# A change to a kernel

A Trainium2 kernel in raw Bass. Each change is traced through the code before it is run; then its result is given, and at the end why.

## The inputs

From the reference program:

~~~python
D_MODEL = 1024
BATCH = 1
SEQ = 256
DEPTH = 2
DEC_BATCH = 8
DEC_SEQ = 4
PAST_LEN = 1024
PAGE_SIZE = 128
N_EVEN = (DEPTH + 1) // 2
N_ODD = DEPTH // 2
D_FF = 2816
EPS = 1e-6
H_A = 8
DH_A = 64
H_IDX = 16
D_IDX = 64
TOPK_MAX = 256
IDX_Q_BLOCK = 64
H_B = 8
DH_B = 64
R_DECAY = 64
R_AAA = 64
R_GATE = 128
D_B_IN = 3 * H_B * DH_B + R_DECAY + R_AAA + R_GATE
LNX_EPS = 64e-5
H_C = 4
DK_C = 64
DV_C = 128
ROPE_BASE = 10000.0
H_D = 4
DK_D = 64
DV_D = 128
CONV_W = 4
CHUNK = 64
D_AB_IN = 3 * H_A * DH_A + H_IDX * D_IDX + D_IDX + H_IDX + D_B_IN
D_AB_OUT = H_A * DH_A + H_B * DH_B
D_CD_IN = 2 * H_C * DK_C + 2 * H_C * DV_C + 2 * H_D * DK_D + 2 * H_D * DV_D + 2 * H_D
D_CD_OUT = H_C * DV_C + H_D * DV_D
kernel_name = 'hybrid_dsa_rwkv7_retnet_mlstm_step'
F32 = jnp.float32
~~~

The reference program's inputs, by name, type and shape:

~~~text
x_prompt: float32 [1, 256, 1024]
x_sample: float32 [8, 4, 1024]
cache_k: float32 [1, 80, 128, 8, 64]
cache_v: float32 [1, 80, 128, 8, 64]
cache_kidx: float32 [1, 80, 128, 64]
state_rwkv: float32 [1, 8, 8, 64, 64]
state_shift: float32 [1, 8, 1792]
state_ret: float32 [1, 8, 4, 64, 128]
state_mlstm_C: float32 [1, 8, 4, 128, 64]
state_mlstm_n: float32 [1, 8, 4, 64]
state_mlstm_m: float32 [1, 8, 4]
state_conv: float32 [1, 8, 3, 512]
page_table: int32 [8, 8]
norm_g: float32 [2, 6, 1024]
ffn_wg: float32 [2, 2, 1024, 2816]
ffn_wu: float32 [2, 2, 1024, 2816]
ffn_wd: float32 [2, 2, 2816, 1024]
ab_w_in: float32 [1, 1024, 4432]
ab_w_out: float32 [1, 1024, 1024]
kidx_g: float32 [1, 64]
rwkv_mu: float32 [1, 1792]
rwkv_w0: float32 [1, 512]
rwkv_w2: float32 [1, 64, 512]
rwkv_a0: float32 [1, 512]
rwkv_a2: float32 [1, 64, 512]
rwkv_g2: float32 [1, 128, 512]
rwkv_kk: float32 [1, 512]
rwkv_ka: float32 [1, 512]
rwkv_rk: float32 [1, 8, 64]
rwkv_lnx_g: float32 [1, 512]
rwkv_lnx_b: float32 [1, 512]
cd_w_in: float32 [1, 1024, 3080]
cd_w_out: float32 [1, 1024, 1024]
ret_gn: float32 [1, 4, 128]
conv_w: float32 [1, 4, 512]
conv_b: float32 [1, 512]
mlstm_if_b: float32 [1, 2, 4]
mlstm_gn: float32 [1, 4, 128]
~~~

## The kernel

This version passes the check below. Parts that the changes do not touch are left out, as marked.

~~~python
from collections import namedtuple
from contextlib import ExitStack
import numpy as np
import concourse.bass as bass
from concourse import mybir
F32 = mybir.dt.float32
I32 = mybir.dt.int32
ALU = mybir.AluOpType
ACT = mybir.ActivationFunctionType
AX_X = mybir.AxisListType.X
P = 128
D_MODEL, D_FF = 1024, 2816
# ... lines 13 to 71 left out
        psum = ctx.enter_context(nc.psum_tensor("psum", [P, 8, BANK], F32))
# ... lines 73 to 134 left out
def act_mask(act, hi, a):
    return act.activation(hi, a, ACT.Copy)
# ... lines 137 to 189 left out
class Pre:
# ... lines 191 to 196 left out
    def act_high(self, act, n):
        c = self.c
        act.activation(c.xhi[:, n], c.x[:, n], ACT.Copy, scale=c.gains[:, self.gain, n:n + 1]).then_inc(c.xhi_made, 1)
    def act_square(self, act, n0, n1):
        act.activation(self.sq[:, n0:n1], self.c.x[:, n0:n1], ACT.Square).then_inc(self.c.x_sq, n1 - n0)
    def act_sd(self, act, bank):
        c = self.c
        act.wait_ge(c.pre_sum, self.nth + 1)
        act.activation(self.sd[:, :], bank[:, 0:NT], ACT.Sqrt, scale=1.0 / D_MODEL,
# ... lines 206 to 211 left out
    def dve_rstd(self, dve):
        c = self.c
        dve.wait_ge(c.pre_sd, self.nth + 1)
        c.link(dve, "dve", dve.reciprocal(c.rstd[:, :], self.sd[:, :]))
# ... lines 216 to 232 left out
class Tail:
# ... lines 234 to 262 left out
    def warm(self, act):
        act.activation(self.sd[:, 0:1], self.c.eps[:, 0:1], ACT.Sqrt)
    def act(self, act, bank):
        c = self.c
        f2 = 1.0 / (self.factor * self.factor)
        act.wait_ge(c.post_sum, self.done + 1)
        act.activation(self.sd[:, :], bank[:, 0:QT], ACT.Sqrt, scale=f2 / D_MODEL,
                       bias=c.eps[:, 0:1] if f2 == 1 else c.eps[:, 1:2]).then_inc(c.post_sd, 1)
# ... lines 271 to 277 left out
    def dve(self, dve):
        c = self.c
        dve.wait_ge(c.post_sd, self.done + 1)
        dve.reciprocal(self.rpost[:, :], self.sd[:, :]).then_inc(c.post_inverse, 1)
# ... lines 282 to 372 left out
def ffn_stage(c, f, pre, next_gain, prefetch):
# ... lines 374 to 444 left out
    def scalar(act):
# ... lines 446 to 451 left out
        for n in range(KT):
# ... lines 453 to 455 left out
            act.activation(y2[:, n % 2], c.banks[4 + n % 2][:, 0:NT], ACT.Square).then_inc(y_squared, 1)
            act.activation(yg[:, n], c.banks[4 + n % 2][:, 0:NT], ACT.Copy, scale=c.gains[:, gain, n:n + 1]).then_inc(y_done, 1)
# ... lines 458 to 537 left out
        for half in range(2):
# ... lines 539 to 588 left out
        mm = pe.matmul(c.banks[7][0:n, i:i + 1], c.rstd[0:1, t0:t0 + n], c.ones[0:1, 0:1], start=True, stop=True)
    mm.then_inc(rt_sum, 1)
CH = 5
L = 64
NP_ = CH * L
HP = 4
# ... lines 595 to 597 left out
Recurrence = namedtuple("Recurrence", (
    "first_loads", "lora_loads", "zeros", "restricted_keys", "sample_decays", "mixing", "last_tokens", "rates_taken", "rows_load", "last_loads", "stores", "inputs", "chunks", "decay_inputs", "lora_out", "decays", "chunks_out",
    "decay_products", "key_squares", "rate_products", "key_norms", "value_products", "chunk_products"))
def recurrence(c, z, ymix, ymix_lo, idx, A, par, zlast, shared, pages, small, out):
    nc = c.nc
    S = {}
    for n in ("mix_loaded", "rows_loaded", "par_loaded", "state_loaded", "shift_ready", "mixed", "lora_in", "lora_sum", "lora_out", "ld_done", "w_done",
              "kk_sq", "kk_sum", "kk_max", "root_done", "inverse_done", "kk_all", "ar_done", "bk_done", "prod_done", "sv_done",
              "act_grp", "act_out", "dve_grp", "dve_out", "pw_sum", "pw_out", "pwt_sum", "pwt_out", "x_sum", "x_out",
              "rhs_sum", "rhs_out", "sa_sum", "sa_out", "y_sum", "y_out", "st_sum", "st_out",
              "i0_sum", "i0_out", "ub_done", "ss_sum", "ss_out", "mean_sum", "yc_done", "yc_sq", "var_all", "var_used", "ss_add", "zeroed"):
        S[n] = c.stage_sem(n + "_rk")
    mu = par[:, 0:14]
    w0, a0, kkw, ka, rk, lng, lnb, omka = (par[:, 14 + 4 * j:18 + 4 * j] for j in range(8))
# ... lines 612 to 620 left out
    f1, f2, f3 = (shared[:, i * HP * NT:(i + 1) * HP * NT].rearrange("p (h t) -> p h t", h=HP) for i in range(3))
    rows8 = shared[0:8, 3 * HP * NT:3 * HP * NT + NT]
    spare = c.ring[:, :].rearrange("p s a k m -> p (s a k m)")
    AR = spare[:, 2 * HP * NP_:4 * HP * NP_].rearrange("p (a h n) -> p a h n", a=2, h=HP)
    BK = spare[:, 0:2 * HP * NP_].rearrange("p (h c a l) -> p h c a l", h=HP, c=CH, a=2)
    BKt = spare[:, 4 * HP * NP_:4 * HP * NP_ + CH * HP * P].rearrange("p (c h n) -> p c h n", c=CH, h=HP)
    G = c.down[:, :].rearrange("p s k m -> p (s k m)")[:, 0:CH * 2 * HP * P].rearrange("p (c q h n) -> p c q h n", c=CH, q=2, h=HP)
    MATS = CH * HP * L
    spare = idx.keys[:, :].rearrange("p b n -> p (b n)")
    PW, PWT = ([spare[:, o:o + MATS].rearrange("p (m l) -> p m l", l=L) for o in os] for os in ((0, MATS), (2 * MATS, 3 * MATS)))
    U = spare[:, 4 * MATS:6 * MATS].rearrange("p (c q h l) -> p c q h l", c=CH, q=2, h=HP)
# ... lines 632 to 643 left out
    AKV = spare[:, NB * HP * L:NB * HP * L + MATS].rearrange("p (c h l) -> p c h l", c=CH, h=HP)
    ST = small[:, 0:2 * HP * L].rearrange("p (a h l) -> p a h l", a=2, h=HP)
    B = c.banks
# ... lines 647 to 649 left out
    def half(q):
        return slice(q * 64, q * 64 + 64)
    def bc(ap, shape):
        return ap.to_broadcast(shape)
    def first_loads(pool):
        pool.wait_ge(A["wi_done"], 1)
        pool.wait_ge(A["ip_rel"], 16)
        for dst, src in ((par[:, 0:14 + 7 * HP], "rk_par"), (shiftT, "shiftT"), (seg[:, :], "seg"), (pair_cols, "pair_cols"), (bmask, "bmask"),
                         (id2, "id2"), (amask, "amask"), (gmask, "gmask")):
            pool.dma_start(dst, c.ins[src]).then_inc(S["mix_loaded"], 16)
    def lora_loads(pool):
        pool.wait_ge(A["mp_done"], 1)
        pool.dma_start(wa2, c.ins["wa2"]).then_inc(S["mix_loaded"], 16)
    def zeros(pool):
        pool.wait_ge(A["kv_used"], NB + 3)
        pool.memset(AR[:, :, :, NT:NP_], 0.0).then_inc(S["zeroed"], 1)
        pool.memset(BK[:, :, 4, :, NS:L], 0.0).then_inc(S["zeroed"], 1)
        pool.wait_ge(A["kv_used"], NB + 4)
        pool.memset(U[:, :, :, :, :], 0.0).then_inc(S["zeroed"], 1)
    def restricted_keys(pool):
        pool.wait_ge(S["x_out"], N_POWERS)
        for h in range(HP):
            pool.tensor_tensor(BKb[:, h], BKt[:, 4, h].rearrange("p (a n) -> p a n", a=1).to_broadcast([P, NB, P]),
                               bmask.rearrange("p (b a) -> p b a", a=1).to_broadcast([P, NB, P]), ALU.mult).then_inc(S["ub_done"], 1)
    def sample_decays(pool):
        for h in range(HP):
            pool.wait_ge(S["ss_add"], h + 1)
# ... lines 677 to 683 stand in the diff
        def step(out_, in0, in1, op):
            nonlocal n
            if n:
                pool.wait_ge(S["mixed"], n)
            pool.tensor_tensor(out_, in0, in1, op).then_inc(S["mixed"], 1)
            n += 1
        def rates(j0, j1, w):
            return mu[:, j0:j1].rearrange("p (j a) -> p j a", a=1).to_broadcast([P, j1 - j0, w])
        d = shared[:, 0:2 * (TP - 1)].rearrange("p (j t) -> p j t", j=2)
        for j in range(0, 14, 2):
            pair = zz[:, j:j + 2]
            step(d, pair[:, :, 0:TP - 1], pair[:, :, 1:TP], ALU.subtract)
            step(d, d, rates(j, j + 2, TP - 1), ALU.mult)
            step(pair[:, :, 1:TP], pair[:, :, 1:TP], d, ALU.add)
# ... lines 698 to 716 left out
    def stores(sp):
# ... lines 718 to 721 left out
        sp.wait_ge(S["st_out"], 4)
# ... lines 723 to 732 left out
    def inputs(dve, ln):
# ... lines 734 to 736 left out
        for h in range(HP):
            dve.tensor_scalar(f1[:, h], k[:, h], kkw[:, h:h + 1], None, ALU.mult).then_inc(S["kk_sq"], 1)
        dve.wait_ge(S["lora_out"], HP)
# ... lines 740 to 742 left out
        ln(last)
        dve.tensor_tensor(e3, e2, e1, ALU.subtract).then_inc(S["kk_max"], 1)
        dve.wait_ge(S["lora_out"], 2 * HP)
        for h in range(HP):
            last = dve.tensor_scalar(f3[:, h], av[:, h], ka[:, h:h + 1], omka[:, h:h + 1], ALU.mult, ALU.add)
        ln(last)
        ln(dve.tensor_tensor(k, k, f3[:, :, :], ALU.mult))
        dve.wait_ge(S["kk_sum"], 1)
        dve.tensor_scalar(rows8, B[1][0:8, 0:NT], 1e-24, None, ALU.max).then_inc(S["kk_max"], 1)
        def scaled(slot_of, a):
            for q in range(2):
                for c0, c1, n in ((0, 4, L), (4, 5, NS)):
                    cols = slice(c0 * L, c0 * L + (c1 - c0) * n)
                    last = dve.tensor_tensor(BK[half(q), :, c0:c1, slot_of(q), 0:n],
# ... lines 757 to 768 stand in the diff
        ln(last)
        dve.scalar_tensor_tensor(AR[:, 0, :, 0:NT], f1[:, :, :], -1.0, e3, ALU.mult, ALU.mult).then_inc(S["ar_done"], 1)
        ln(dve.tensor_tensor(f2[:, :, :], f1[:, :, :], av[:, :, :], ALU.mult))
        scaled(lambda q: q, f2).then_inc(S["bk_done"], 1)
        dve.wait_ge(S["bk_done"], 1)
        for h in range(HP):
            dve.scalar_tensor_tensor(e2[:, h], r[:, h], rk[:, h:h + 1], k[:, h], ALU.mult, ALU.mult).then_inc(S["prod_done"], 1)
    def chunks(dve, ln):
        for c_ in range(CH):
            var = 0 if c_ < 4 else 1
# ... lines 779 to 791 stand in the diff
            for c_ in range(CH):
                last = dve.tensor_tensor(X[half(q), c_ * HP:c_ * HP + HP], G[half(q), c_, q, :, 0:L],
                                         bc(id2[half(q), :].rearrange("p (a n) -> p a n", a=1), [64, HP, L]), ALU.add)
        last.then_inc(S["x_out"], 1)
        dve.wait_ge(S["x_out"], 1)
        n = 0
        for it in range(1, 6):
            for g, (m0, m1) in enumerate(GROUPS[it > 1]):
                n += 1
                dve.wait_ge(S["x_sum"], n)
                w = (m1 - m0) * L
                dve.tensor_tensor(X[:, m0:m1], X[:, m0:m1], B[6 + n % 2][:, 0:w].rearrange("p (m n) -> p m n", n=L), ALU.add).then_inc(S["x_out"], 1)
            if it == 2:
                dve.wait_ge(A["kv_used"], NB + 5)
# ... lines 806 to 811 left out
        for h in range(HP):
            last = dve.tensor_tensor(f1[:, h], B[h][:, 0:NT], v[:, h], ALU.mult)
            last.then_inc(S["sv_done"], 1)
        ln(dve.memset(RS[:, :, :], 0.0))
        dve.wait_ge(S["act_out"], 3 * CH)
        dve.tensor_copy(RHS[:, :, :], AKV[:, 0]).then_inc(S["rhs_out"], 1)
        def state(c_):
# ... lines 819 to 821 left out
            if c_ == 0:
                dve.tensor_tensor(ST[:, 0], ps, wc, ALU.mult).then_inc(S["st_out"], 1)
            else:
                dve.wait_ge(S["st_out"], c_)
                ln(dve.tensor_tensor(STt[:, :, :], ps, ST[:, (c_ - 1) % 2], ALU.add))
                dve.tensor_tensor(ST[:, c_ % 2], STt[:, :, :], wc, ALU.mult).then_inc(S["st_out"], 1)
        def right_side(c_):
            dve.wait_ge(S["rhs_sum"], c_ + 1)
            dve.tensor_tensor(RHS[:, :, :], AKV[:, c_], B[0][:, 0:256].rearrange("p (h n) -> p h n", h=HP), ALU.add).then_inc(S["rhs_out"], 1)
        def gated_bonus(h):
            dve.scalar_tensor_tensor(f1[:, h], f1[:, h], lnb[:, h:h + 1], Gt[:, h], ALU.add, ALU.mult)
        state(0)
        dve.wait_ge(S["rhs_sum"], 1)
        for q in range(2):
            lo = slice(q * 64, q * 64 + NS)
            last = dve.tensor_tensor(RS[lo], AKV[lo, 4], B[4][lo, 0:256].rearrange("p (h n) -> p h n", h=HP), ALU.add)
# ... lines 838 to 840 left out
        dve.wait_ge(S["lora_out"], 4 * HP)
# ... lines 842 to 866 left out
        dve.wait_ge(S["root_done"], 2)
        dve.reciprocal(rows8, rows8).then_inc(S["inverse_done"], 1)
        sample_state(2)
        split_pair(c, dve, out.first, 1)
        for h in range(HP):
            dve.wait_ge(S["var_all"], h + 1)
            dve.tensor_tensor(f3[:, h], f3[:, h], B[2 + h % 2][:, 0:NT], ALU.mult).then_inc(S["var_used"], 1)
            dve.wait_ge(S["var_used"], h + 1)
            dve.tensor_tensor(ymix[:, 4 + h], f3[:, h], f1[:, h], ALU.add).then_inc(out.ymix_made, 1)
            if h:
                low_part(3 + h)
        low_part(7)
        sample_state(3)
        dve.wait_ge(out.slot_free, 16)
        split_pair(c, dve, out.first, 2)
        split_pair(c, dve, out.first, 3)
    def decay_inputs(act):
        act.wait_ge(S["mixed"], MIXED)
        act.activation(decay_in, decay_in, ACT.Tanh).then_inc(S["lora_in"], 1)
    def lora_out(act):
        act.activation(gate_in, gate_in, ACT.Sigmoid).then_inc(S["lora_in"], 1)
# ... lines 888 to 906 stand in the diff
            act.activation(Gt[:, h], free[h][:, 0:NT], ACT.Copy).then_inc(S["lora_out"], 1)
        act.wait_ge(S["zeroed"], 3)
        for c_ in range(CH):
            act.wait_ge(S["act_grp"], c_ + 1)
            n = L if c_ < 4 else NS
            for q in range(2):
                lo = (1 - q) * 64
                last = act.activation(U[lo:lo + n, c_, q], B[1 + c_ % 3][lo:lo + n, 0:256].rearrange("p (h l) -> p h l", h=HP), ACT.Copy)
            last.then_inc(S["act_out"], 1)
        for c_ in range(CH):
            act.wait_ge(S["act_grp"], CH + c_ + 1)
# ... lines 918 to 924 stand in the diff
            for g, (m0, m1) in enumerate(GROUPS[it > 1]):
                n += 1
                act.wait_ge(S["pw_sum"], n)
                w = (m1 - m0) * L
                act.activation(PW[dst][:, m0:m1], B[g][:, 0:w].rearrange("p (m n) -> p m n", n=L), ACT.Copy).then_inc(S["pw_out"], 1)
                if it < 5:
                    act.wait_ge(S["pwt_sum"], n)
                    act.activation(PWT[dst][:, m0:m1], B[3 + g][:, 0:w].rearrange("p (m n) -> p m n", n=L), ACT.Copy).then_inc(S["pwt_out"], 1)
        for h in range(HP):
            act.activation(e3[:, h], Gt[:, h], ACT.Copy, scale=lng[:, h:h + 1]).then_inc(S["lora_out"], 1)
        act.wait_ge(S["i0_sum"], 1)
        act.activation(I0[:, :, :, :], B[5][:, 0:256].rearrange("p (h a t) -> p h a t", h=HP, a=2), ACT.Copy).then_inc(S["i0_out"], 1)
        def solved(c_, n, bank):
            act.wait_ge(S["sa_sum"], n)
            for q in range(2):
                last = act.activation(U[half(q), c_, q], B[bank][half(q), 0:256].rearrange("p (h l) -> p h l", h=HP), ACT.Copy)
            last.then_inc(S["sa_out"], 1)
        def outputs(c_, n, bank):
            act.wait_ge(S["y_sum"], n)
            w = L if c_ < 4 else NS
            act.activation(yT[:, :, c_ * L:c_ * L + w], B[bank][:, 0:HP * w].rearrange("p (h t) -> p h t", h=HP), ACT.Copy).then_inc(S["y_out"], 1)
# ... lines 946 to 955 left out
        act.activation(lw[0:8, 0, 0:1], c.eps[0:8, 0:1], ACT.Sqrt)
        act.wait_ge(out.ymix_made, 1)
        for k_ in range(4):
            act_mask(act, c.xhi[:, k_], ymix[:, k_]).then_inc(out.ymix_high, 1)
        for h in range(HP):
            act.wait_ge(S["yc_done"], h + 1)
            act.activation(f2[:, h], e2[:, h], ACT.Square).then_inc(S["yc_sq"], 1)
        act.wait_ge(S["i0_sum"], 2)
        act.activation(rows8, B[6][0:8, 0:NT], ACT.Sqrt, scale=1.0 / 64, bias=c.eps[0:8, 3:4]).then_inc(S["root_done"], 1)
        act.wait_ge(S["var_all"], HP)
        for h in range(HP):
            act.wait_ge(out.ymix_made, 2 + h)
            act_mask(act, c.xhi[:, 4 + h], ymix[:, 4 + h]).then_inc(out.ymix_high, 1)
    def decay_products(pe):
        pe.wait_ge(S["mix_loaded"], 16 * 9)
        pe.wait_ge(S["lora_in"], 1)
        pe.wait_ge(A["mb_done"], 6)
        pe.wait_ge(A["op_out"], 4)
        for h in range(HP):
            pe.matmul(early[h][:, 0:NT], wa2[0:64, h * P:h * P + P], decay_in, start=True, stop=True).then_inc(S["lora_sum"], 1)
    def key_squares(pe):
        pe.wait_ge(S["ld_done"], 1)
        for h in range(HP):
            mm = pe.matmul(B[1][0:8, 0:NT], pair_cols[:, h], f2[:, h], start=(h == 0), stop=(h == HP - 1))
        mm.then_inc(S["kk_sum"], 1)
    def rate_products(pe):
        for h in range(HP):
            pe.wait_ge(S["lora_out"], h + 1)
            pe.matmul(early[h][:, 0:NT], wa2[64:128, h * P:h * P + P], z[64:128, Z_WA], start=True, stop=True).then_inc(S["lora_sum"], 1)
    def key_norms(pe):
        pe.wait_ge(S["rows_loaded"], 16)
        pe.wait_ge(S["inverse_done"], 1)
        for h in range(HP):
            pe.matmul(free[h][:, 0:NT], pair_rows[:, h], rows8, start=True, stop=True).then_inc(S["kk_all"], 1)
    def rates_taken(pe):
        pe.wait_ge(S["lora_out"], 2 * HP)
    def value_products(pe):
        pe.wait_ge(S["lora_in"], 2)
        pe.wait_ge(S["par_loaded"], 16)
        pe.wait_ge(S["ar_done"], 1)
        for h in range(HP):
            pe.matmul(free[h][:, 0:NT], g2[:, h * P:h * P + P], gate_in, start=True, stop=True).then_inc(S["lora_sum"], 1)
        pe.wait_ge(S["lora_out"], 3 * HP)
        pe.wait_ge(S["mixed"], MIXED)
        for c_ in range(CH):
            n = L if c_ < 4 else NS
            if c_ >= 3:
                pe.wait_ge(S["act_out"], c_ - 2)
            for q in range(2):
                lo = (1 - q) * 64
                for h in range(HP):
                    mm = pe.matmul(B[1 + c_ % 3][lo:lo + n, h * L:h * L + L], v[:, h, c_ * L:c_ * L + n],
                                   c.ident[:, half(q)], start=True, stop=True)
# ... lines 1009 to 1014 stand in the diff
                mm = pe.transpose(B[1 + (CH + c_) % 3][:, h * P:h * P + P], BK[:, h, c_].rearrange("p a l -> p (a l)"), c.ident[:, :])
            mm.then_inc(S["act_grp"], 1)
# ... lines 1017 to 1047 stand in the diff
        def transposed(src, m, q, it):
            return G[half(q), m // HP, q, m % HP, 0:L] if it == 1 else PWT[src][half(q), m]
        n = 0
        for it in range(1, 6):
            src, dst = (it - 1) % 2, it % 2
            n0 = n
            groups = GROUPS[it > 1]
            if it == 2:
                pe.wait_ge(S["pw_out"], n)
                pe.wait_ge(S["pwt_out"], n)
            for g, (m0, m1) in enumerate(groups):
                n += 1
                if it > 2:
                    pe.wait_ge(S["pw_out"], n - len(groups))
                    pe.wait_ge(S["pwt_out"], n - len(groups))
                for m in range(m0, m1):
                    for q in range(2):
                        mm = pe.matmul(B[g][half(q), (m - m0) * L:(m - m0) * L + L], transposed(src, m, q, it), PW[src][half(q), m], start=True, stop=True)
                mm.then_inc(S["pw_sum"], 1)
                if it < 5:
                    if n == 1:
                        pe.wait_ge(S["act_out"], 3 * CH)
                    for m in range(m0, m1):
                        for q in range(2):
                            mm = pe.matmul(B[3 + g][half(q), (m - m0) * L:(m - m0) * L + L], PW[src][half(q), m], transposed(src, m, q, it), start=True, stop=True)
                    mm.then_inc(S["pwt_sum"], 1)
            n = n0
            for g, (m0, m1) in enumerate(groups):
# ... lines 1076 to 1083 left out
                for m in range(m0, m1):
                    for q in range(2):
                        mm = pe.matmul(B[6 + n % 2][half(q), (m - m0) * L:(m - m0) * L + L], PW[dst][half(q), m], X[half(q), m], start=True, stop=True)
# ... lines 1087 to 1092 left out
        for b in range(NB):
            for h in range(HP):
                for q in range(2):
                    mm = pe.matmul(B[5][half(q), 0:256].rearrange("p (h a t) -> p h a t", h=HP, a=2)[:, h, :, b * TS:b * TS + TS],
                                   s0t[half(q), b, h], AR[half(q), :, h, TP + b * TS:TP + b * TS + TS], start=True, stop=True)
# ... lines 1098 to 1100 left out
        both = [(h, q) for h in range(HP) for q in range(2)]
        def right_side(c_):
            pe.wait_ge(S["st_out"], c_)
            for h, q in both:
                mm = pe.matmul(B[0][half(q), h * L:h * L + L], AR[half(q), 0, h, c_ * L:c_ * L + L], ST[half(q), (c_ - 1) % 2, h], start=True, stop=True)
# ... lines 1106 to 1111 left out
        def state(c_, n):
            pe.wait_ge(S["sa_out"], n)
            if c_ > 0:
                pe.wait_ge(S["st_out"], c_)
            for h, q in both:
                mm = pe.matmul(B[3][half(q), h * L:h * L + L], BKt[:, c_, h, half(q)], U[:, c_, q, h], start=True, stop=True)
            mm.then_inc(S["st_sum"], 1)
        def inner(c_, bank, n=L):
            for h, q in both:
                mm = pe.matmul(B[bank][half(q), h * n:h * n + n], U[:, c_, q, h], G[:, c_, q, h, L:L + n], start=(h == 0), stop=(c_ == 0), skip_group_check=True)
            return mm
        def outer(c_):
            for h, q in both:
                mm = pe.matmul(B[2][half(q), h * L:h * L + L], ST[half(q), (c_ - 1) % 2, h], AR[half(q), 1, h, c_ * L:c_ * L + L], start=False, stop=True, skip_group_check=True)
            mm.then_inc(S["y_sum"], 1)
        def sample_state(h):
            for b in range(NB):
                for q in range(2):
                    mm = pe.matmul(B[4 + h % 2][half(q), b * L:b * L + L], BKb[:, h, b, half(q)], U[:, 4, q, h], start=True, stop=True)
# ... lines 1131 to 1164 left out
        pe.wait_ge(S["st_out"], 4)
# ... lines 1166 to 1169 left out
        for h in range(HP):
            pe.wait_ge(S["yc_sq"], h + 1)
            mm = pe.matmul(B[6][0:8, 0:NT], pair_cols[:, h], f2[:, h], start=(h == 0), stop=(h == HP - 1))
# ... lines 1173 to 1176 left out
        def spread(h):
            if h >= 2:
                pe.wait_ge(S["var_used"], h - 1)
            pe.matmul(B[2 + h % 2][:, 0:NT], pair_rows[:, h], rows8, start=True, stop=True).then_inc(S["var_all"], 1)
# ... lines 1181 to 1184 left out
        pe.wait_ge(S["inverse_done"], 2)
# ... lines 1186 to 1190 left out
        for k_ in range(4, KT):
            for n in range(4):
                out.product(pe, n, k_)
        pe.wait_ge(S["ss_add"], HP)
    return Recurrence(first_loads=first_loads, lora_loads=lora_loads, zeros=zeros, restricted_keys=restricted_keys, sample_decays=sample_decays, mixing=mixing, last_tokens=last_tokens, rates_taken=rates_taken, rows_load=rows_load, last_loads=last_loads, stores=stores,
                      inputs=inputs, chunks=chunks, decay_inputs=decay_inputs, lora_out=lora_out, decays=decays, chunks_out=chunks_out,
                      decay_products=decay_products, key_squares=key_squares, rate_products=rate_products, key_norms=key_norms, value_products=value_products,
                      chunk_products=chunk_products)
GROUPS = (((0, 8), (8, 16), (16, 20)), ((0, 8), (8, 16)))
N_POWERS = 1 + len(GROUPS[0]) + 4 * len(GROUPS[1])
NEG = -1.0e30
TAKEN = -3.0e38
KP = 64
KS = 256
# ... lines 1205 to 1211 stand in the diff
class IndexKeys:
    def __init__(self, c, ctx):
        self.table = c.sb("table", [1, NB * NPG], I32, ctx=ctx)
        self.keys = c.sb("index_keys", [P, NB, PAST], ctx=ctx)
        self.table_loaded, self.landed = c.stage_sem("table_loaded"), c.stage_sem("index_keys_landed")
        self.par_loaded = c.stage_sem("par_loaded_ds")
        self.kidg = c.sb("kidg", [P, 1], ctx=ctx)
        self.cmask = c.sb("cmask", [P, 2, TP], ctx=ctx)
        self.nmask, self.nmask32 = c.sb("nmask", [P, 9], ctx=ctx), c.sb("nmask32", [NS, NS], ctx=ctx)
        self.shared_cols = c.sb("esel", [P, P], ctx=ctx)
        self.esel = self.shared_cols[0:16, :]
        self.wmask = c.sb("wmask", [P, 4, NS], ctx=ctx)
        self.bsel = c.sb("bsel", [NS, 2, P], ctx=ctx)
        self.numbers = {}
    def read_numbers(self, sp, c, *sequences):
        for b in sequences:
            self.numbers[b] = [sp.value_load(self.table[0:1, bass.ds(b * NPG + j, 1)], min_val=0, max_val=c.n_pool - 1) for j in range(NPG)]
def dsa_stage(c, z, vtok, ymix, ymix_lo, idx, pre, joined):
# ... lines 1230 to 1235 left out
    S = {n: c.stage_sem(n + "_ds") for n in (
# ... lines 1237 to 1240 left out
        "ks_sum", "ks_out", "mb_sum", "mb_done", "ss_nb", "ss_exp", "ss_norm", "st_sum", "st_out", "pv_sum", "pv_out", "kv_used")}
    kv_landed = [c.stage_sem(f"kv_landed{i}") for i in range(6)]
    S["par_loaded"] = idx.par_loaded
    with ExitStack() as ctx:
# ... lines 1245 to 1251 left out
        eight_pages = sb("eight_pages", [P, NPG, 512])
# ... lines 1253 to 1285 left out
        rk = recurrence(c, z, ymix, ymix_lo, idx, S, par, zlast, shared, eight_pages, two_pages, joined)
# ... lines 1287 to 1296 left out
        B = c.banks
        q, k, qz_src, ki = z[:, 0:4], z[:, 4:8], z[:, 8:16], z[:, 30]
        def half(u):
            return slice(u * 64, u * 64 + 64)
        def quarter(s):
            return slice(s * NS, s * NS + NS)
        def sync(sp):
            def load(src, b, slot, js=range(NPG), signal=None):
# ... lines 1305 to 1307 left out
            def load_halves(src, b, slots_of, used):
                for u in range(2):
                    sp.wait_ge(S["kv_used"], used - 1 + u)
# ... lines 1311 to 1336 left out
            for u in range(2):
                sp.wait_ge(S["kv_used"], 2 + 2 * u)
                for b in range(4, 8):
                    load("cache_k", b, KEY_SLOTS[b], range(4 * u, 4 * u + 4))
            for u in range(2):
                sp.wait_ge(S["kv_used"], 6 + 2 * u)
                for b in range(2, 6):
                    load("cache_v", b, VALUE_SLOTS[b], range(4 * u, 4 * u + 4))
            rk.rows_load(sp)
            load_halves("cache_v", 6, VALUE_SLOTS, 10)
            sp.wait_ge(c.stored, 48)
            sp.wait_ge(S["ki_done"], 1)
            c.store(sp, c.outs["kidx"], ki[0:64])
            rk.last_loads(sp)
            rk.stores(sp)
            stores_done(c, sp)
        def gpsimd(pool):
            pool.wait_ge(z_done, 1)
            pool.memset(qi[:, :, :, :, :], 0.0).then_inc(S["qz_zero"], 1)
            pool.wait_ge(c.pair_done, first + npairs + 2)
            pool.wait_ge(S["qz_zero"], 1)
            pool.memset(qz[:, :, :, :], 0.0).then_inc(S["qz_zero"], 1)
            rk.first_loads(pool)
            pool.wait_ge(S["is_out"], 2)
# ... lines 1361 to 1367 stand in the diff
            rk.sample_decays(pool)
        def tensor(pe):
            def values_in(i, ks):
                project_values(c, pe, first + npairs, lambda i, mm: mm.then_inc(*((v_sum, 1) if i < 2 else (c.pair_done, 2))), (i,), ks)
            def index_scores(i):
                if i >= 2:
                    pe.wait_ge(S["ip_rel"], 2 * i - 2)
                for e in range(2):
                    for t in range(2):
                        p_ = (i + t) % 2
                        mm = pe.matmul(B[(2 * i + t) % 4][:, e * TP:(e + 1) * TP], qz_src[half(p_), 2 * (i // 2) + e, t * P:(t + 1) * P],
                                       ki[half(p_), 0:TP], start=True, stop=True)
                        if e == 1:
                            mm.then_inc(S["ip_sum"], 1)
# ... lines 1382 to 1415 left out
            for n in range(12):
                g, ch = n // 3, n % 3
                c0, w = CHUNKS[ch]
                if ch == 0:
                    pe.wait_ge(idx.landed, 16 * NB * NPG)
# ... lines 1421 to 1449 left out
            def key_scores(g):
                if g == 0:
                    pe.wait_ge(S["qz_done"], 1)
                    pe.wait_ge(S["is_out"], 2)
                else:
                    pe.wait_ge(S["ks_out"], 3)
                four = range(4 * g, 4 * g + 4)
                for b in four:
                    pe.wait_ge(kv_landed[KEY_SLOTS[b]], 128 * KEY_LOADS[b])
                for ch, (c0, w) in enumerate(CHUNKS):
                    for h in range(HP):
                        for b in four:
                            kb = slots[KEY_SLOTS[b]].rearrange("p (j h n) -> p j h n", j=NPG, h=HP)
                            rhs = kb[:, 4 * ch:4 * ch + 4, h] if ch < 2 else k[:, h, TP:NT]
                            mm = pe.matmul(B[5 + ch][32 * (b % 4):32 * (b % 4) + 32, 0:w], qz[:, b, h], rhs, start=(h == 0), stop=(h == HP - 1))
                    if ch < 2:
                        mm.then_inc(S["kv_used"], 2)
                mm.then_inc(S["ks_sum"], 4)
            for h in range(8):
                if h == 0:
                    pe.wait_ge(S["mp_done"], 1)
                if h >= 2:
                    pe.wait_ge(S["sp_exp"], h - 1)
                out = [B[h % 2][:, t * TP:(t + 1) * TP] for t in range(2)]
                for t in range(2):
                    pe.matmul(out[t], q[half(h % 2), h // 2, t * P:(t + 1) * P], k[half(h % 2), h // 2, 0:TP], start=(t == 0), stop=False, skip_group_check=True)
# ... lines 1476 to 1487 stand in the diff
            pe.wait_ge(S["ms_done"], 1)
            pe.wait_ge(S["ks_out"], 6)
            for n in range(6):
                g, ch = n // 3, n % 3
                c0, w = CHUNKS[ch]
# ... lines 1493 to 1499 stand in the diff
                for m in range(3):
                    n = 3 * g + m
                    if n >= 3:
                        pe.wait_ge(S["st_out"], n - 2)
                    for j in range(4 * m, min(4 * m + 4, 9)):
                        w = P if j < 8 else NS
                        mm = pe.transpose(B[m][0:w, (j - 4 * m) * P:(j - 4 * m + 1) * P], sc[:, g, j * P:j * P + w], c.ident[:, :])
                    mm.then_inc(S["st_sum"], 1)
            def heads_transposed(g):
                pe.wait_ge(S["pv_out"], g + 1)
                for h in range(HP):
                    mm = pe.transpose(B[6 * g][:, h * P:h * P + P], pa_flat[:, g, h * P:h * P + P], c.ident[:, :])
                mm.then_inc(S["pv_sum"], 1)
            def sample_values(seqs, js):
                g = seqs[0] // 4
                for j in js:
                    for b in seqs:
                        cols = slice(32 * (b % 4), 32 * (b % 4) + 32)
                        if j < NPG:
                            mm = pe.matmul(B[5 + g][cols, :], pts[:, g, j, cols], page_of(VALUE_SLOTS[b], j), start=(j == 0), stop=False)
                        else:
                            mm = pe.matmul(B[5 + g][cols, :], pts[0:NS, g, 8, cols], vtok[0:NS, 2, :], start=False, stop=True)
                return mm
            def pages_landed(seqs):
# ... lines 1524 to 1543 stand in the diff
            heads_transposed(0)
            heads_transposed(1)
            rk.chunk_products(pe)
        def pt_out(act, h):
            act.wait_ge(S["pt_sum"], h + 1)
            if h >= 2:
                act.wait_ge(S["op_sum"], h - 1)
            act.activation(pt[:, h % 2], B[2 + h % 2][:, :].rearrange("p (k n) -> p k n", k=2), ACT.Copy).then_inc(S["pt_out"], 1)
        def scalar(act):
            pre.act_sd(act, B[6])
            act.wait_ge(z_done, 1)
            act.dma_start(idx.table[:, :], c.ins["table"]).then_inc(idx.table_loaded, 16)
            act.wait_ge(idx.table_loaded, 16)
            with act.Fori(0, NB) as b:
                for j in range(NPG):
                    page = act.value_load(idx.table[0:1, bass.ds(b * NPG + j, 1)], min_val=0, max_val=c.n_pool - 1)
                    act.dma_start(idx.keys[:, bass.ds(b, 1), j * P:(j + 1) * P].rearrange("p a n -> p (a n)"),
                                  c.ins["cache_i"][bass.ds(page, 1)].rearrange("a p n -> (a p) n")).then_inc(idx.landed, 16)
            def value_rows(i):
# ... lines 1563 to 1567 left out
                act.activation(vtok[0:n, i], B[4 + i][0:n, :], ACT.Copy, scale=rt[0:n, i:i + 1]).then_inc(v_done, 1)
            act.wait_ge(z_done, npairs)
            act.activation(kisq[:, :], ki, ACT.Square).then_inc(S["ki_sq"], 1)
            act.wait_ge(v_sum, 1)
            for i, (t0, n) in enumerate(TOK):
                act.activation(rt[0:n, i:i + 1], B[7][0:n, i:i + 1], ACT.Copy).then_inc(rt_ready, 1)
            act.wait_ge(rt_ready, 3)
            act.wait_ge(S["ki_sum"], 1)
            act.activation(kisd[:, :], B[0][:, 0:NT], ACT.Sqrt, scale=1.0 / 64, bias=c.eps[:, 0:1]).then_inc(S["ki_sd"], 1)
# ... lines 1577 to 1592 left out
            def keys_out(g):
                for ch, (c0, w) in enumerate(CHUNKS):
                    act.wait_ge(S["ks_sum"], 4 * g + 4)
                    act.activation(sc[:, g, c0:c0 + w], B[5 + ch][:, 0:w], ACT.Copy).then_inc(S["ks_out"], 1)
            def norm(h):
                act.wait_ge(S["ri_done"], h + 1)
                for t in range(2):
                    ins = act.activation(pa[:, h % 2, t], pa[:, h % 2, t], ACT.Copy, scale=ri[:, h % 2, t:t + 1])
# ... lines 1601 to 1616 left out
            rk.decay_inputs(act)
# ... lines 1618 to 1620 left out
            def weights_out(g):
                for m in range(3):
                    act.wait_ge(S["st_sum"], 3 * g + m + 1)
                    if m < 2:
                        act.activation(pts[:, g, 4 * m:4 * m + 4], B[m][:, :].rearrange("p (j r) -> p j r", j=4), ACT.Copy).then_inc(S["st_out"], 1)
                    else:
                        act.activation(pts[0:NS, g, 8], B[m][0:NS, 0:P], ACT.Copy).then_inc(S["st_out"], 1)
            def values_out(g):
                act.wait_ge(S["kv_used"], NB + 2 * g + 3)
                act.activation(pa_flat[:, g], B[5 + g][:, :], ACT.Copy).then_inc(S["pv_out"], 1)
            weights_out(0)
            rk.lora_out(act)
            weights_out(1)
            rk.decays(act)
            values_out(0)
            values_out(1)
            rk.chunks_out(act)
        def vector(dve):
# ... lines 1639 to 1643 left out
            ln(dve.reciprocal(kisd[:, :], kisd[:, :]))
# ... lines 1645 to 1680 left out
            def sample_queries():
                dve.wait_ge(S["qz_zero"], 2)
                rk.last_tokens(dve)
# ... lines 1684 to 1693 left out
            def norm(h):
                bf = h % 2
                dve.wait_ge(S["sp_exp"], h + 1)
                dve.reciprocal(ri[:, bf], rs[:, bf]).then_inc(S["ri_done"], 1)
# ... lines 1698 to 1747 left out
            for i in range(ROUNDS[0]):
                top_eight(i)
            sample_queries()
            for h in range(8):
# ... lines 1752 to 1754 left out
                for i in range(ROUNDS[h], ROUNDS[h + 1]):
                    top_eight(i)
                    if i == ROUNDS[h] + 1:
                        norm(h)
                if ROUNDS[h] == ROUNDS[h + 1]:
# ... lines 1760 to 1776 left out
            def divided(g):
                dve.wait_ge(S["ss_exp"], g + 1)
                ln(dve.reciprocal(ris[:, g:g + 1], rss[:, g:g + 1]))
# ... lines 1780 to 1786 left out
            rk.inputs(dve, ln)
# ... lines 1788 to 1792 left out
            last.then_inc(joined.ymix_made, 1)
            rk.chunks(dve, ln)
# ... lines 1795 to 1826 left out
def cd_stage(c, z, vtok, ymix, ymix_lo, params, pre, out):
# ... lines 1828 to 1832 left out
    ymix_made, ymix_high, ymix_split = out.ymix_made, out.ymix_high, out.ymix_split
    states_stored, wt_made = out.slot_free, c.sem("wt_made_cd")
    S = {n: c.sem(n + "_cm") for n in (
        "n_loaded", "rs_loaded", "c_loaded", "rot_sum", "rope_done", "qdec_done", "ext_pad", "conv_out", "conv_done", "silu_done",
        "gate_x", "gate_ln", "gate_arg", "gate_exp", "s_sum", "s_out", "kt_sum", "kt_out", "y_sum", "y_out", "rp_sum", "rp_out",
        "vb_done", "rn_sum", "rn_out", "gut_sum", "m_sum", "e_arg", "e_exp", "qk_sum", "a_done", "emj_sum", "emj_out", "sq_sum", "qsc_done",
        "wt_sum", "c_kept", "kd_sum", "kd_out", "num_sum", "h_done", "cp_sum", "cp_out", "kb_done", "cn_sum", "cn_out", "n_sum", "n_out",
        "mean_sum", "yc_done", "yc_sq", "var_sum", "var_sd", "var_rows", "var_all", "var_used", "gates_done", "padded")}
    with ExitStack() as ctx:
# ... lines 1842 to 1887 left out
        B = c.banks
        vc, vd = vtok[:, 0:3], vtok[:, 3:6]
        Q, K, GC, OG = z[:, 0:2], z[:, 2:4], z[:, 4:8], z[:, 12:16]
        def half(u):
            return slice(u * 64, u * 64 + 64)
# ... lines 1893 to 1946 left out
        def vector(dve):
# ... lines 1948 to 2091 left out
            def reciprocal_rows(i):
                dve.wait_ge(S["var_sd"], i + 1)
                dve.reciprocal(sd_rows[i][0:8], sd_rows[i][0:8]).then_inc(S["var_rows"], 1)
            def normalised(h, bank):
# ... lines 2096 to 2100 left out
                dve.tensor_tensor(ymix[:, h], yc[:, h], ymix[:, h], ALU.mult).then_inc(ymix_made, 1)
# ... lines 2102 to 2118 left out
            for h in range(4):
# ... lines 2120 to 2124 left out
                ln(dve.reciprocal(hr[:, :], hd[:, :]))
# ... lines 2126 to 2149 left out
        def scalar(act):
            def value_rows(w, i):
# ... lines 2152 to 2156 left out
                act.activation(vtok[0:n, 3 * w + i], B[4 + i][0:n, :], ACT.Copy, scale=rt[0:n, i:i + 1]).then_inc(v_done, 1)
# ... lines 2158 to 2161 left out
            for i, (t0, n) in enumerate(TOK):
                act.activation(rt[0:n, i:i + 1], B[7][0:n, i:i + 1], ACT.Copy).then_inc(rt_ready, 1)
# ... lines 2164 to 2175 left out
            for h in range(4):
                act.wait_ge(S["y_sum"], h + 1)
                act.activation(hN[:, h], B[h][:, 0:NT], ACT.Copy).then_inc(S["y_out"], 1)
# ... lines 2179 to 2188 left out
            act.activation(rsp[:, :, :], B[4][:, 0:256].rearrange("p (h e) -> p h e", h=2), ACT.Copy).then_inc(S["rp_out"], 1)
            for h in range(4):
                act.wait_ge(S["yc_done"], h + 1)
                act.activation(ysq[:, h], yc[:, h], ACT.Square).then_inc(S["yc_sq"], 1)
            def deviation(i, bank):
                act.wait_ge(S["var_sum"], i + 1)
                act.activation(sd_rows[i][0:8], B[bank][0:8, 0:NT], ACT.Sqrt, scale=1.0 / P, bias=c.eps[0:8, 2:3]).then_inc(S["var_sd"], 1)
# ... lines 2196 to 2203 left out
            for b in range(NB):
                act.activation(KB[:, :, b], kws[0:NS, 2].rearrange("p (h d) -> p h d", h=4), ACT.Copy, scale=bm[:, b:b + 1]).then_inc(S["kb_done"], 1)
            def high_part(h):
                act.wait_ge(ymix_made, h + 1)
# ... lines 2208 to 2212 left out
            for h in range(4):
                for b in range(NB):
                    act.activation(c0[:, b, h], c0[:, b, h], ACT.Copy, scale=carp[:, h, b:b + 1]).then_inc(S["c_kept"], 1)
# ... lines 2216 to 2220 left out
            act.activation(csp[:, :, :], B[2][:, 0:256].rearrange("p (h d) -> p h d", h=4), ACT.Copy).then_inc(S["cp_out"], 1)
            for h in range(4, 8):
                act.wait_ge(S["yc_done"], h + 1)
                act.activation(ysq[:, h], yc[:, h], ACT.Square).then_inc(S["yc_sq"], 1)
# ... lines 2225 to 2227 left out
            act.activation(nsp[:, :], B[3][0:1, 256:512], ACT.Copy).then_inc(S["n_out"], 1)
# ... lines 2229 to 2428 left out
class JoinedOut:
    def __init__(self, c, name, first, ymix_lo, banks):
# ... lines 2431 to 2433 left out
        self.ymix_made, self.ymix_high, self.ymix_split = (c.sem(f"ymix_{n}_{name}") for n in ("made", "high", "split"))
# ... lines 2435 to 2440 left out
        mm = three_products(pe, c.banks[self.banks[n]][:, 0:NT], c.whi[:, s, n % 2, k], c.ring_lo[:, s, n % 2, k], c.xhi[:, k], self.ymix_lo[:, k],
                            k == 0, k == KT - 1)
        if k == KT - 1:
            mm.then_inc(*((c.pair_done, 1) if n % 2 else (self.out_sum, 1)))
def out_stage(c, name, ymix, ymix_lo, gain, next_gain, prefetch, sent=0, joined=None):
# ... lines 2446 to 2478 left out
    def scalar(act):
# ... lines 2480 to 2483 left out
        for n in range(KT):
# ... lines 2485 to 2490 left out
            act.activation(y2[:, n % 2], c.banks[out_banks[n]][:, 0:NT], ACT.Square).then_inc(y_squared, 1)
            act.activation(yg[:, n], c.banks[out_banks[n]][:, 0:NT], ACT.Copy, scale=c.gains[:, gain, n:n + 1]).then_inc(y_done, 1)
# ... lines 2493 to 2594 left out
def lay_out_dsa(m, i):
    m["table"] = i["page_table"].reshape(1, NB * NPG)
# ... lines 2597 to 2642 left out
    last = np.concatenate([TP - 1 - np.arange(TP), np.tile(TS - 1 - np.arange(TS), P // TS)]).reshape(3, P).T
# ... lines 2644 to 2719 left out
~~~

## The check

Each version is built for the chip and then run in the instruction-level simulator with its race detector on. The run must end, and the outputs must be finite and agree with the reference within bounds. A version can fail by a data race, a semaphore race, a deadlock, NaN or inf, wrong values, a read of memory that it has not written, or a refusal by the build. The simulator fills memory that was never written with NaN and refuses most reads of bytes that still belong to an earlier tile.

## Change 1, to the kernel above

~~~diff
--- before.py
+++ after.py
@@ -677,7 +677,8 @@
             pool.tensor_tensor(s0t[:, :, h], s0t[:, :, h], bc(e1[:, h, TP + TS - 1:NT:TS].rearrange("p (b a) -> p b a", a=1), [P, NB, L]),
                                ALU.mult).then_inc(S["ss_out"], 1)
     def mixing(pool):
-        pool.wait_ge(S["mix_loaded"], 16 * 9)
+        pool.wait_ge(S["mix_loaded"], 16 * 8)
+        lora_loads(pool)
         pool.wait_ge(S["shift_ready"], 1)
         zz = z[:, 16:30]
         n = 0
@@ -757,12 +758,12 @@
                                              a[half(q), :, cols].rearrange("p h (c l) -> p h c l", l=n),
                                              e2[half(q), :, cols].rearrange("p h (c l) -> p h c l", l=n), ALU.mult)
             return last
+        dve.wait_ge(S["root_done"], 1)
+        dve.reciprocal(rows8, rows8).then_inc(S["inverse_done"], 1)
         dve.wait_ge(S["w_done"], 3)
         dve.wait_ge(S["zeroed"], 2)
         dve.tensor_tensor(AR[:, 1, :, 0:NT], r, e1, ALU.mult)
         scaled(lambda q: 1 - q, k)
-        dve.wait_ge(S["root_done"], 1)
-        dve.reciprocal(rows8, rows8).then_inc(S["inverse_done"], 1)
         for h in range(HP):
             dve.wait_ge(S["kk_all"], h + 1)
             last = dve.tensor_tensor(f1[:, h], f1[:, h], free[h][:, 0:NT], ALU.mult)
@@ -779,13 +780,13 @@
             for q in range(2):
                 g = 2 * c_ + q
                 dve.wait_ge(S["dve_grp"], g + 1)
-                last = dve.tensor_tensor(G[:, c_, q], B[4 + g % 2][:, :].rearrange("p (h n) -> p h n", h=HP),
+                last = dve.tensor_tensor(G[:, c_, q], B[4 + g % 4][:, :].rearrange("p (h n) -> p h n", h=HP),
                                          bc(gmask[:, var:var + 1, :], [P, HP, P]), ALU.mult).then_inc(S["dve_out"], 1)
         for c_ in range(CH):
             var = 0 if c_ < 4 else 1
             g = 10 + c_
             dve.wait_ge(S["dve_grp"], g + 1)
-            dve.tensor_tensor(PW[0][:, c_ * HP:c_ * HP + HP], B[4 + g % 2][:, 0:256].rearrange("p (h n) -> p h n", h=HP),
+            dve.tensor_tensor(PW[0][:, c_ * HP:c_ * HP + HP], B[4 + g % 4][:, 0:256].rearrange("p (h n) -> p h n", h=HP),
                               bc(amask[:, var:var + 1, :], [P, HP, L]), ALU.mult).then_inc(S["dve_out"], 1)
         dve.wait_ge(S["dve_out"], 15)
         for q in range(2):
@@ -888,19 +889,18 @@
         for h in range(HP):
             act.wait_ge(S["lora_sum"], h + 1)
             act.activation(e1[:, h], early[h][:, 0:NT], ACT.Sigmoid, bias=w0[:, h:h + 1]).then_inc(S["lora_out"], 1)
+        act.wait_ge(S["kk_sq"], HP)
+        act.activation(f2[:, :, :], f1[:, :, :], ACT.Square).then_inc(S["ld_done"], 1)
         for h in range(HP):
             act.wait_ge(S["lora_sum"], HP + h + 1)
             act.activation(av[:, h], early[h][:, 0:NT], ACT.Sigmoid, bias=a0[:, h:h + 1]).then_inc(S["lora_out"], 1)
     def decays(act):
-        act.wait_ge(S["kk_sq"], HP)
-        act.activation(f2[:, :, :], f1[:, :, :], ACT.Square).then_inc(S["ld_done"], 1)
-        act.wait_ge(S["kk_max"], 1)
+        act.wait_ge(S["kk_max"], 2)
+        act.activation(rows8, rows8, ACT.Sqrt).then_inc(S["root_done"], 1)
         act.activation(e3, e3, ACT.Exp).then_inc(S["w_done"], 1)
         act.activation(e1, e2, ACT.Exp).then_inc(S["w_done"], 1)
         act.wait_ge(S["w_done"], 2)
         act.activation(e2, e2, ACT.Exp, scale=-1.0).then_inc(S["w_done"], 1)
-        act.wait_ge(S["kk_max"], 2)
-        act.activation(rows8, rows8, ACT.Sqrt).then_inc(S["root_done"], 1)
     def chunks_out(act):
         for h in range(HP):
             act.wait_ge(S["lora_sum"], 2 * HP + h + 1)
@@ -918,7 +918,7 @@
             act.activation(BKt[:, c_], B[1 + (CH + c_) % 3][:, :].rearrange("p (h l) -> p h l", h=HP), ACT.Copy).then_inc(S["act_out"], 1)
         for c_ in range(CH):
             act.wait_ge(S["dve_grp"], 16 + c_)
-            act.activation(AKV[:, c_], B[4 + (15 + c_) % 2][:, 0:256].rearrange("p (h n) -> p h n", h=HP), ACT.Copy).then_inc(S["act_out"], 1)
+            act.activation(AKV[:, c_], B[4 + (15 + c_) % 4][:, 0:256].rearrange("p (h n) -> p h n", h=HP), ACT.Copy).then_inc(S["act_out"], 1)
         n = 0
         for it in range(1, 6):
             src, dst = (it - 1) % 2, it % 2
@@ -1009,6 +1009,7 @@
             mm.then_inc(S["act_grp"], 1)
     def chunk_products(pe):
         pe.wait_ge(S["bk_done"], 1)
+        pe.wait_ge(S["lora_out"], 3 * HP)
         for c_ in range(CH):
             pe.wait_ge(S["act_out"], CH + c_ - 2)
             for h in range(HP):
@@ -1017,31 +1018,31 @@
         g = 0
         for c_ in range(CH):
             for q in range(2):
-                if g >= 2:
-                    pe.wait_ge(S["dve_out"], g - 1)
+                if g >= 4:
+                    pe.wait_ge(S["dve_out"], g - 3)
                 for h in range(HP):
-                    mm = pe.matmul(B[4 + g % 2][:, h * P:h * P + P], BK[half(q), h, c_].rearrange("p a l -> p (a l)"),
+                    mm = pe.matmul(B[4 + g % 4][:, h * P:h * P + P], BK[half(q), h, c_].rearrange("p a l -> p (a l)"),
                                    AR[half(q), :, h, c_ * L:c_ * L + L], start=True, stop=True)
                 mm.then_inc(S["dve_grp"], 1)
                 g += 1
         for c_ in range(CH):
-            pe.wait_ge(S["dve_out"], g - 1)
+            pe.wait_ge(S["dve_out"], g - 3)
             for h in range(HP):
                 for q in range(2):
-                    mm = pe.matmul(B[4 + g % 2][half(q), h * L:h * L + L], AR[half(q), 0, h, c_ * L:c_ * L + L],
+                    mm = pe.matmul(B[4 + g % 4][half(q), h * L:h * L + L], AR[half(q), 0, h, c_ * L:c_ * L + L],
                                    BK[half(q), h, c_, q], start=True, stop=True)
             mm.then_inc(S["dve_grp"], 1)
             g += 1
         pe.wait_ge(S["act_out"], CH)
         for c_ in range(CH):
-            if c_ < 2:
-                pe.wait_ge(S["dve_out"], g - 1)
+            if c_ < 4:
+                pe.wait_ge(S["dve_out"], g - 3)
             else:
-                pe.wait_ge(S["act_out"], 2 * CH + c_ - 1)
+                pe.wait_ge(S["act_out"], 2 * CH + c_ - 3)
             for h in range(HP):
                 for q in range(2):
                     o = half(1 - q)
-                    mm = pe.matmul(B[4 + g % 2][half(q), h * L:h * L + L], G[o, c_, q, h, 0:L], U[o, c_, q, h], start=True, stop=True)
+                    mm = pe.matmul(B[4 + g % 4][half(q), h * L:h * L + L], G[o, c_, q, h, 0:L], U[o, c_, q, h], start=True, stop=True)
             mm.then_inc(S["dve_grp"], 1)
             g += 1
         pe.wait_ge(S["act_out"], 2 * CH)
@@ -1205,7 +1206,7 @@
 PAST = 1024
 NPG = 8
 QW = KS + 8
-ROUNDS = (6, 10, 14, 23, 27, 31, 33, 33, 33)
+ROUNDS = (6, 10, 14, 26, 28, 31, 33, 33, 33)
 KEYS = PAST + NS
 CHUNKS = ((0, 512), (512, 512), (PAST, NS))
 SCALE_A = 64 ** -0.5
@@ -1361,7 +1362,6 @@
             for s in range(4):
                 pool.dma_start(iss[:, s * KS:(s + 1) * KS], iq[quarter(s), 0:KS]).then_inc(S["q_moved"], 16)
                 pool.dma_start(iss[:, PAST + s * 8:PAST + s * 8 + 8], iq[quarter(s), KS:QW]).then_inc(S["q_moved"], 16)
-            rk.lora_loads(pool)
             rk.mixing(pool)
             rk.zeros(pool)
             rk.restricted_keys(pool)
@@ -1476,12 +1476,14 @@
                 for t in range(2):
                     mm = pe.matmul(out[t], c.ident[:, :], mp[:, t], start=False, stop=True, skip_group_check=True)
                 mm.then_inc(S["sp_sum"], 1)
+                if h == 7:
+                    key_scores(1)
                 if h >= 1:
                     probs_out(h - 1)
                 if h >= 2:
                     values(h - 2)
-                if h in (2, 6):
-                    key_scores(h // 4)
+                if h == 2:
+                    key_scores(0)
             probs_out(7)
             values(6)
             values(7)
@@ -1493,7 +1495,6 @@
                 if n >= 2:
                     pe.wait_ge(S["mb_done"], n - 1)
                 pe.matmul(B[6 + n % 2][:, 0:w], bsel[:, g], iss[:, c0:c0 + w], start=True, stop=True).then_inc(S["mb_sum"], 1)
-            rk.decay_products(pe)
             pe.wait_ge(S["pt_out"], 8)
             def weights_transposed(g):
                 pe.wait_ge(S["ss_norm"], g + 1)
@@ -1524,20 +1525,23 @@
                 for b in seqs:
                     pe.wait_ge(kv_landed[VALUE_SLOTS[b]], 128 * VALUE_LOADS[b])
             weights_transposed(0)
+            rk.decay_products(pe)
             pe.wait_ge(S["st_out"], 3)
             pe.wait_ge(v_done, 3)
             pages_landed(range(4))
             sample_values(range(4), range(4)).then_inc(S["kv_used"], 1)
             rk.rate_products(pe)
             weights_transposed(1)
-            sample_values(range(4), range(4, NPG + 1)).then_inc(S["kv_used"], 2)
+            sample_values(range(4), range(4, 6))
+            pe.wait_ge(S["st_out"], 5)
             rk.key_squares(pe)
+            sample_values(range(4), range(6, NPG + 1)).then_inc(S["kv_used"], 2)
             pe.wait_ge(S["st_out"], 6)
             rk.rates_taken(pe)
             pages_landed((4, 5))
+            rk.key_norms(pe)
             pe.wait_ge(kv_landed[4], 256)
             sample_values(range(4, 8), range(4))
-            rk.key_norms(pe)
             pe.wait_ge(kv_landed[5], 256)
             sample_values(range(4, 8), range(4, NPG + 1)).then_inc(S["kv_used"], 2)
             rk.value_products(pe)
~~~

### Trace

**Step 1. The hunks.**
- `mixing`: waits `mix_loaded` for 16 * 8, then calls `lora_loads`. Touches `mix_loaded`, `mp_done`, `wa2`.
- `inputs`: `root_done` wait and `rows8` reciprocal move ahead of the `w_done` wait.
- `chunks`: banks `4 + g % 2` become `4 + g % 4`, so B[6] and B[7] join.
- `lora_out`/`decays`: the square into `f2` moves between the two sigmoid loops; the Sqrt of `rows8` moves ahead of the Exps.
- `chunks_out`: AKV banks become `4 + (15 + c_) % 4`.
- `chunk_products`: a `lora_out` 3 * HP wait, four-bank rotation, waits `g - 3` and `2 * CH + c_ - 3`.
- `ROUNDS`: entries 3 and 4 become 26, 28.
- `gpsimd`: the separate `lora_loads` call goes.
- `tensor`: `key_scores(1)` to h == 7; `decay_products`, `key_squares`, `key_norms` move; a `st_out` 5 wait is added.

**Step 2. `mix_loaded`.** Can the wait at 128 be met by the wrong DMAs? `first_loads` lists eight sources, so eight DMAs give 128. The ninth is issued by the same queue only after that wait, so it cannot supply any part of it. `decay_products` waits for 16 * 9 = 144, the full count. Mixing reads `mu`, covered by the eight. The `wa2` load keeps its `mp_done` wait. Clean.

**Step 3. `rows8`, `f2` and `kk_max`.** ACT now waits `kk_max` 2. DVE increments it after `e3` and after the `rows8` max, so 2 covers both; `e2` precedes `e3` through `ln(last)`. DVE reaches the max after `kk_sum` 1 and `lora_out` 8. ACT gives `lora_out` 8 in `lora_out(act)`, ahead of `decays`. `key_squares` needs `ld_done`, given by ACT after `kk_sq` 4, which DVE gives at the head of `inputs`. The waits in lines 734 to 736 are left out, and nothing printed makes a cycle.
Could the earlier write of `f2` hit a DVE temporary in lines 740 to 742? The old square waited only for `kk_sq` 4 and was not ordered after those lines either. Other holders of the `shared` bytes are in lines left out.

**Step 4. `key_squares` in B[1].** Formerly `ld_done` followed `weights_out(1)`; now it precedes it. Does ACT still read B[1]? `weights_out` counts 1, 2, 3 for g = 0 and 4, 5, 6 for g = 1; m = 1 of g = 1 is count 5. `pe.wait_ge(S["st_out"], 5)` stands just before `key_squares`, so B[1] is free. The B[5] sums continue in another bank, with `start=(j == 0)` only at j = 0, so their bits survive the interruption.

**Step 5. `key_norms` and `decay_products`.** `key_norms` waits `rows_loaded`; `rows_load(sp)` is issued before `load_halves("cache_v", 6, ...)`, so it never needed the landing that PE now waits for later. `inverse_done` needs `root_done`, and ACT gets there after `st_sum` 6, which `weights_transposed(1)` has already produced. `decay_products` after `weights_transposed(0)` needs `ss_norm` 1, from DVE's `divided` before `inputs`. ACT takes `weights_out(0)` before `lora_out`, the matching order. The exact `early` and `free` tables are left out.

**Step 6. `ROUNDS` and `key_scores(1)`.** The h loop: h = 2 runs 14 to 25 with `norm` at 15; h = 3 runs 26, 27 with `norm` at 27; h = 4 runs 28 to 30 with `norm` at 29; h = 5 runs 31, 32 with `norm` at 32. Each `norm` is hit and the total stays 33. `key_scores(1)` waits `ks_out` 3 and page landings whose `kv_used` values 2 and 4 came from `key_scores(0)`. It follows the `sp_sum` of h = 7, so it holds no increment that its own waits visibly need.

**Step 7. Rotation arithmetic.** For g = 4, bank 4 was last used by g = 0, and `dve_out` 1 = g - 3 covers it. At g = 9 the previous user is 5 and the wait is 6. At g = 10 it is 6 and 7. At g = 14 it is 10 and 11. AKV: g = 15 waits 12 for user 11, g = 18 waits 15 for user 14; g = 19 waits `act_out` 11, the first AKV copy, user 15. Readers use the same index. Later, B[6] and B[7] in the X products follow the `act_out` 3 * CH wait at n == 1 in PE order. The rotation is sound within itself.

**Step 8. First entry into the new banks.** Groups g = 0 to 3 carry no `dve_out` wait: `if g >= 4`. Who last used B[6] and B[7]? `lora_out` 12 says ACT has read `free`, which deals with that table. B[6] has another user. `heads_transposed(1)` writes `B[6 * g]` = B[6] and increments `pv_sum`, and is the PE call immediately before `rk.chunk_products(pe)`.
Who reads it? ACT's printed sequence is `values_out(0)`, `values_out(1)`, `rk.chunks_out(act)`, and none of these reads B[6] before AKV. GpSimd cannot access PSUM. That leaves DVE, in the left-out lines 1788 to 1792 between `rk.inputs(dve, ln)` and `last.then_inc(joined.ymix_made, 1)`. The reading cannot follow `rk.chunks`, because its X phase itself uses B[6].

**Step 9. Is there a chain from that read to g = 2?** PE's waits between `heads_transposed(1)` and g = 2 are:
- `bk_done` 1, given inside `inputs`, before DVE's reading of the heads.
- `lora_out` 12, given by ACT's `Gt` copies, which wait only for `lora_sum`.
- `act_out` 3 up to 7, given by ACT after `act_grp` and `zeroed` 3; `zeroed` comes from GpSimd after `kv_used`.

None passes through DVE after `pv_sum` 2. The first signal that would is `dve_out` 1, first waited for at g = 4. So at g = 2 (c_ = 1, q = 0) PE writes `B[6][:, h * P:h * P + P]` while DVE's reading of the transposed sample heads is unordered. Previously groups stayed in B[4] and B[5], and B[6] was touched only after DVE's `dve_out` 15 stage. The Trainium skill's PSUM page has a TensorE write and a VectorE read of one bank and quadrant raise a collision, and calls for semaphore guarding by bank.

**Step 10. Weighing.** Steps 2 to 7 leave nothing certain. Step 9 is an unordered PE write against a DVE read of B[6]. The reader's exact line is left out, but the printed engine streams leave only DVE, before `chunks`. PE's preceding transposes may usually give DVE time, so values could come out right, yet a race detector judges order rather than luck. No deadlock is met earlier. The forecast is a data race on PSUM bank 6 at g = 2.

Verdict before the run: it fails with a data race (chance of passing: 14 in 100).

### Result

The version failed with a data race.

~~~text
PsumBankConflict: PSUM bank conflict (core 0): PE WRITE(psum) and the earlier DVE READ(psum) both use PSUM bank 6, partitions 0-31, and nothing orders them: the earlier instruction is DVE instruction #501 and engine PE is only synchronized with DVE instructions through #482.
Prior Instruction I-6321 : DVE TensorCopy out=[dt.float32@ymix_85_set+1136:[[2304, 64], [1, 16]]] in=[dt.float32@psum_set+3480:[[4096, 64], [32, 4], [1, 4]]] 
Current Instruction I-3536 :  PE Matmult out=[dt.float32@psum_set+3072:[[4096, 128], [1, 128]]] in=[dt.float32@ring_60_set+2624:[[8192, 64], [1280, 2], [1, 64]], dt.float32@ring_60_set+128:[[8192, 64], [1, 128]]] start_tensor_calc=True stop_tensor_calc=True tile_size=(64, 128) tile_position=(0, 0) 
~~~

## Trying a fix

Steps 8 and 9 found this. PE instruction I-3536, `psum_set+3072`, is g = 2 in B[6]; DVE instruction #501, I-6321, reads `psum_set+3480` there. PE knows DVE only through #482. A repair can wait for `ymix_made` 1, signalled before `rk.chunks`, without delaying B[4] and B[5].

~~~diff
--- before.py
+++ after.py
@@ -1019,4 +1019,6 @@
         for c_ in range(CH):
             for q in range(2):
+                if g == 2:
+                    pe.wait_ge(out.ymix_made, 1)
                 if g >= 4:
                     pe.wait_ge(S["dve_out"], g - 3)
~~~

`joined` reaches `recurrence` as `out`, and ACT already takes `out.ymix_made` 1 as leave to read `ymix[:, 0:4]`, so it likely follows every head copy. DVE gives it before `rk.chunks`, hence before needing `dve_grp`; both transposes precede the wait on PE, so no cycle shows. B[7] at g = 3 comes after it too. The remaining risk is a fault behind this one, in left-out bank tables or in the shifted `ROUNDS` schedule. Chance of passing: 85 in 100.

The patched version passed the check.

The run confirms that the wait closes the reported conflict and brings no deadlock; it was not run on a chip. The patch cures the fault and keeps the four-bank rotation. It gives up the overlap of g = 2 with DVE's head copies, and that of g = 3 too, since PE issues it behind the same wait. That `ymix_made` 1 follows every copy rested on left-out lines, and the check agrees. B[7] at g = 3 needed no wait of its own. No hunk was tested alone.

## Why change 1 failed

The Trainium skill's PSUM page gives the rule: a TensorE write and a VectorE read of one bank and quadrant at once collide, with wrong data and error 1004. In the passing kernel the groups kept to B[4] and B[5], and B[6] came only after `dve_out` waits, which DVE signals after its head copies. A chip would be harmed if the two accesses overlapped, and also if the PE write came first, since it overwrites the transposed heads; this was not run on a chip.

The trace in hindsight. Steps 8 and 9 decided it. One sentence of step 8 is false: it says that none of ACT's printed calls reads B[6] before AKV, but `values_out(1)` reads it through `B[5 + g]`. That read is harmless here, because `heads_transposed(1)` waits for `pv_out` 2 before it writes the bank. The conclusion of the two steps holds: the DVE reader of B[6], placed by elimination in left-out lines, is the TensorCopy into `ymix` that the message names, and no wait reached it before g = 2.

Steps 3 and 5 left the `shared` bytes and the `early` and `free` tables open. The patched version keeps those lines, so no check objects to them in the simulator; that settles nothing about a chip.

To carry over. When a PSUM rotation is widened, list for each newly added bank its last writer and reader before the loop, and find a wait that covers that reader before the first trip into the bank, since the rotation's own waits start only once it wraps.
